# A change to a kernel

A Trainium2 kernel in raw Bass. Each change is traced through the code before it is run; then its result is given, and at the end why.

## The inputs

From the reference program:

~~~python
D_MODEL = 1024
BATCH = 1
SEQ = 128
DEPTH = 2
DEC_BATCH = 1
DEC_SEQ = 512
PAST_LEN = 128
GRID_W = 64
Q_BLOCK = 128
ROPE_THETA = 10000.0
DIFF_HEADS = 4
DIFF_HEAD_DIM = 64
DIFF_V_DIM = 2 * DIFF_HEAD_DIM
DIFF_QK_WIDTH = DIFF_HEADS * 2 * DIFF_HEAD_DIM
DIFF_WIDTH = DIFF_HEADS * DIFF_V_DIM
GQA_HEADS = 8
GQA_KV_HEADS = 2
GQA_HEAD_DIM = 64
GQA_GROUP = GQA_HEADS // GQA_KV_HEADS
GQA_WIDTH = GQA_HEADS * GQA_HEAD_DIM
GQA_KV_WIDTH = GQA_KV_HEADS * GQA_HEAD_DIM
FOURIER_GROUPS = 4
FOURIER_GROUP_DIM = 128
FOURIER_WIDTH = FOURIER_GROUPS * FOURIER_GROUP_DIM
N_BRANCH = 3
BRANCH_WIDTH = 512
IN_SIZES = (DIFF_QK_WIDTH, DIFF_QK_WIDTH, DIFF_WIDTH, GQA_WIDTH, GQA_KV_WIDTH, GQA_KV_WIDTH,
            FOURIER_WIDTH, N_BRANCH * D_MODEL)
IN_COLS = sum(IN_SIZES)
PEER_HEADS = 8
PEER_KEYS = 128
PEER_EXPERTS = PEER_KEYS * PEER_KEYS
PEER_QUERY_DIM = 128
PEER_HALF = PEER_QUERY_DIM // 2
PEER_TOPK = 16
PEER_CHUNK = 128
DEEPNORM_ALPHA = (2 * DEPTH) ** 0.25
def setup_inputs(seed: int = 0) -> dict:
    key = jax.random.key(seed)
    ks = jax.random.split(key, 24)
    def nrm(k, shape, scale):
        return jax.random.normal(k, shape, jnp.float32) * scale
    d = D_MODEL
    return {
        'x_prompt': nrm(ks[0], (BATCH, SEQ, d), 1.0),
        'x_sample': nrm(ks[1], (DEC_BATCH, DEC_SEQ, d), 1.0),
        'cache_diff_k': nrm(ks[2], (DEC_BATCH, DEPTH, PAST_LEN, DIFF_HEADS, 2 * DIFF_HEAD_DIM), 1.0),
        'cache_diff_v': nrm(ks[3], (DEC_BATCH, DEPTH, PAST_LEN, DIFF_HEADS, DIFF_V_DIM), 1.0),
        'cache_gqa_k': nrm(ks[4], (DEC_BATCH, DEPTH, PAST_LEN, GQA_KV_HEADS, GQA_HEAD_DIM), 1.0),
        'cache_gqa_v': nrm(ks[5], (DEC_BATCH, DEPTH, PAST_LEN, GQA_KV_HEADS, GQA_HEAD_DIM), 1.0),
        'c': nrm(ks[6], (DEC_BATCH, d), 1.0),
        'c_ctx': nrm(ks[7], (d,), 1.0),
        'w_mod': nrm(ks[8], (DEPTH, d, 6 * d), 0.5 * d ** -0.5),
        'b_mod': nrm(ks[9], (DEPTH, 6 * d), 0.01),
        'w_in': nrm(ks[10], (DEPTH, d, IN_COLS), d ** -0.5),
        'diff_lam': nrm(ks[11], (DEPTH, 4, DIFF_HEAD_DIM), 0.1),
        'diff_norm_g': 1.0 + nrm(ks[12], (DEPTH, DIFF_V_DIM), 0.01),
        'q_norm_g': 1.0 + nrm(ks[13], (DEPTH, GQA_HEAD_DIM), 0.01),
        'k_norm_g': 1.0 + nrm(ks[14], (DEPTH, GQA_HEAD_DIM), 0.01),
        'w_branch': nrm(ks[15], (DEPTH, N_BRANCH, BRANCH_WIDTH, d), DEEPNORM_BETA * BRANCH_WIDTH ** -0.5),
        'w_out': nrm(ks[16], (DEPTH, d, d), DEEPNORM_BETA * d ** -0.5),
        'ln_g': 1.0 + nrm(ks[17], (DEPTH, 2, d), 0.01),
        'ln_b': nrm(ks[18], (DEPTH, 2, d), 0.01),
        'peer_wq': nrm(ks[19], (DEPTH, d, PEER_HEADS * PEER_QUERY_DIM), d ** -0.5),
        'peer_subkeys': nrm(ks[20], (DEPTH, PEER_HEADS, 2, PEER_KEYS, PEER_HALF), PEER_HALF ** -0.5),
        'peer_u': nrm(ks[21], (DEPTH, PEER_EXPERTS, d), d ** -0.5),
        'peer_v': nrm(ks[22], (DEPTH, PEER_EXPERTS, d), DEEPNORM_BETA),
    }
def setup_inputs(seed=0):
    import zlib
    import numpy as np
    out = dict(_drawn_inputs(seed))
    spreads = {}
    factors = {'cache_diff_k': 7.599,
     'cache_diff_v': 7.265,
     'cache_gqa_k': 8.0,
     'cache_gqa_v': 8.0,
     'b_mod': 3.993,
     'diff_lam': 8.0,
     'diff_norm_g': 8.0,
     'q_norm_g': 8.0,
     'k_norm_g': 5.68}
    for name, (base, spread) in spreads.items():
        noise = np.random.default_rng([zlib.crc32(name.encode()), seed]).standard_normal(out[name].shape)
        drawn = base * np.exp(spread * noise) if base else spread * noise
        out[name] = __import__('jax').numpy.asarray(drawn.astype(out[name].dtype))
    for name, factor in factors.items():
        out[name] = (out[name] * factor).astype(out[name].dtype)
    return out
~~~

## The kernel

This version passes the check below. Parts that the changes do not touch are left out, as marked.

~~~python
from contextlib import ExitStack
import concourse.bass as bass
from concourse import mybir
from concourse.alu_op_type import AluOpType as ALU
F32 = mybir.dt.float32
F32R = mybir.dt.float32r
U32 = mybir.dt.uint32
ACT = mybir.ActivationFunctionType
AX = mybir.AxisListType
P = 128
D = 1024
KC = D // P
LAYERS = 2
NT = 5
# ... lines 15 to 25 left out
MOD1, GQ, KV, DQ, DK, DV, FZ, DFT, MOD2 = 0, 8, 10, 11, 13, 15, 17, 19, 21
# ... lines 27 to 33 left out
N_MOD = 24
N_COL = 6
# ... lines 36 to 41 left out
UNITS = 8
N_UNIT = NT * UNITS
TURN_GROUPS = 12
N_T = NT * TURN_GROUPS
# ... lines 46 to 55 left out
N_QUAD = ND * QUADS
N_SPLIT = 2 * NB
PARAM_DMAS = 4
EXPERTS = KEYS * KEYS
PHASES = 2 * NS
GB = 8
# ... lines 62 to 69 stand in the diff
          y, new_dk, new_dv, new_gk, new_gv, gate_matrix):
    ctx = ExitStack()
    with ctx:
        def sem(name):
            return ctx.enter_context(nc.semaphore(name))
        slab_floats = 53200
        slab_at = -(-nc.sbuf_base // 32) * 32
        ctx.enter_context(nc.sbuf_tensor("slab", [P, slab_floats], F32))
        def at(name, shape, offset, dt=F32):
            size = 1
            for s in shape:
                size *= s
            assert offset + size <= slab_floats, (name, offset, size)
            t = nc.alloc_sbuf_tensor_at(name, [P] + list(shape), dt, offset=slab_at + 4 * offset)
            return t, offset + -(-size // 8) * 8
        o = 0
        const, o = at("const", [NCONST], o)
        row_at = o
        row, o = at("row", [512], o)
        sidx, _ = at("sidx", [NS, P], row_at, U32)
        sgate, _ = at("sgate", [NS, P], row_at + NS * P)
# ... lines 91 to 97 stand in the diff
        std, o = at("std", [64], o)
        rstd, o = at("rstd", [64], o)
        lamw, o = at("lamw", [16], o)
        smx, o = at("smx", [2, 2], o)
        nbias, o = at("nbias", [2, 2], o)
        rsum, o = at("rsum", [2, 2], o)
# ... lines 104 to 108 left out
        hT, o = at("hT", [KC, T], o)
# ... lines 110 to 114 left out
        hT_lo, _ = at("hT_lo", [KC, T], ht_at, F32R)
        h_hi, _ = at("h_hi", [KC, T], x_at, F32R)
# ... lines 117 to 136 left out
        acs, _ = at("acs", [2, 2, 512], tmp_at)
        prob, t = at("prob", [2, 2, 640], tmp_at)
        wd, t = at("wd", [2, 640], t)
        pT, t = at("pT", [2, 2, 5, P], t)
        o = t
        mhi, t = at("mhi", [2, SLOT], ck_at, F32R)
# ... lines 143 to 155 stand in the diff
        gate1, _ = at("gate1", [2, D], tmp_at + 3840)
        mrow, _ = at("mrow", [1024], slab_floats - 1024)
        o = arena
        stg, o = at("stg", [2, NB, 2, 64], o)
        xn2, _ = at("xn2", [NT, D], arena)
# ... lines 161 to 182 left out
        hT_hi, o = at("hT_hi", [KC, TD], o, F32R)
# ... lines 184 to 197 left out
        ident = const[:, C_ID:C_ID + P]
        iota = const[:, C_IOTA:C_IOTA + P]
        ropec = const[:, C_ROPEC:C_ROPEC + P].rearrange("p (t f) -> p t f", t=4)
        ropes = const[:, C_ROPES:C_ROPES + P].rearrange("p (t f) -> p t f", t=4)
        PS = ctx.enter_context(nc.psum_tensor("PS", [P, 8 * 512], F32))
        def bank(b, a=0, e=512):
            return PS[:, b * 512 + a:b * 512 + e]
        def two_banks(b, n):
            return PS[:, b * 512:(b + 2) * 512].rearrange("p (b n) -> p b n", b=2)[:, :, 0:n]
        slot_full = [sem(f"slot_full{i}") for i in range(RING)]
        setup = sem("setup")
        ring_free = sem("ring_free")
        layer_free = sem("layer_free")
        params = sem("params")
# ... lines 212 to 217 stand in the diff
        col_full = sem("col_full")
        mod_ready = sem("mod_ready")
        diag_ready = sem("diag_ready")
        row_full = sem("row_full")
        row_ready = sem("row_ready")
# ... lines 223 to 237 left out
        lam_exp = sem("lam_exp")
        qcur_ready = sem("qcur_ready")
        s_full = sem("s_full")
        tail_full = sem("tail_full")
        mx_ready = sem("mx_ready")
        p_ready = sem("p_ready")
        w_ready = sem("w_ready")
        t_full = sem("t_full")
        pT_ready = sem("pT_ready")
        o_full = sem("o_full")
        o_ready = sem("o_ready")
        dn_ready = sem("dn_ready")
        br_full = sem("br_full")
        br_ready = sem("br_ready")
        x_away = sem("x_away")
        x_back = sem("x_back")
# ... lines 254 to 307 left out
        last_use = [(mod_full, N_MOD, k + 1) for k in range(8)]
        last_use += [(z_full, N_Z, 5 * (k + 1)) for k in range(11)]
        last_use += [(f1_full, N_F, N_F)] * 2
        last_use += [(mod_full, N_MOD, k + 1) for k in range(8, 24)]
# ... lines 312 to 317 left out
        last_use += [(q_full, N_Q, k + 1) for k in range(4)]
        last_use += [(q_full, N_Q, 4 + 2 * (k + 1)) for k in range(4)]
        assert len(last_use) == PEER
        def turn_group(u, m):
            return u if u < 4 else 4 + 2 * (u - 4) + m
# ... lines 323 to 330 stand in the diff
                sp.dma_start(ring[:, POSITION[n], :],
                             weights[bass.ds(l * PER_LAYER + n, 1)].rearrange("o p f -> (o p) f")
                             ).then_inc(slot_full[POSITION[n]], 16)
            with sp.Fori(0, LAYERS) as l:
                for n in range(PEER + RING):
# ... lines 336 to 381 left out
        def _(pool):
            pool.dma_start(const[:, :], consts).then_inc(setup, 16)
            pool.dma_start(x[:, :, :], x_in.rearrange("t p d -> p t d")).then_inc(setup, 16)
            pool.dma_start(cnd[:, :, :], cond.rearrange("p (k s) -> p k s", s=2)).then_inc(setup, 16)
# ... lines 386 to 442 left out
        def _(pe):
            mm = nc.tensor.matmul
            def group(out, pairs):
                for n, (a, b) in enumerate(pairs):
                    last = mm(out, a, b, start=(n == 0), stop=(n == len(pairs) - 1))
                return last
            def turn(out, in_):
                return nc.tensor.transpose(out, in_, ident)
            with pe.Fori(0, LAYERS) as l:
                def three(out, a_hi, a_lo, b_hi, b_lo, first, final):
                    mm(out, a_hi, b_hi, start=first, stop=False)
                    mm(out, a_hi, b_lo, start=False, stop=False)
                    return mm(out, a_lo, b_hi, start=False, stop=final)
# ... lines 456 to 472 stand in the diff
                    depth = 2 if part == 0 else NT
                    for t in tiles:
                        pe.wait_ge(xn_ready, layer_at(l, 10, 5 * part + t + 1))
                        for h in range(2):
                            j = 10 * part + 2 * t + h
                            if 2 * t + h >= 4:
                                pe.wait_ge(hT_ready, layer_at(l, N_HT, j - 3))
                            for c in range(4):
                                last = turn(bank(4 + j % 4, c * P, c * P + P), src[:, t % depth, (4 * h + c) * P:(4 * h + c + 1) * P])
# ... lines 482 to 484 left out
                def project(k):
                    pe.wait_ge(in_lo_ready, layer_at(l, N_IN, k + 1))
                    w_hi = in_hi[k % 2][:, :].rearrange("p (k n) -> p k n", k=KC)
                    w_lo = ring_lo[:, POSITION[GQ + k], :].rearrange("p (k n) -> p k n", k=KC)
                    for t in range(NT):
# ... lines 490 to 494 left out
                        for c in range(KC):
                            last = three(bank(j % 4, 0, 256), h_hi[:, c, t * P:t * P + P], hT_lo[:, c, t * P:t * P + P],
                                         w_hi[:, c, :], w_lo[:, c, :], c == 0, c == KC - 1)
                        last.then_inc(z_full, 1)
                tr = [0]
                def qk_turn(ins):
# ... lines 501 to 503 left out
                    for c, a in enumerate(ins):
                        last = turn(bank(4 + j % 2, c * P, c * P + P), a)
# ... lines 506 to 531 left out
                def dft_tokens(k):
                    if k >= 1:
                        pe.wait_ge(f1_ready, layer_at(l, N_F, k))
                    if k == 0:
                        for g in range(4):
                            b = 4 + g // 2
                            last = mm(bank(b, 256 * (g % 2), 256 * (g % 2) + 256), z[:, 1, 0, g * P:g * P + P],
                                      const[:, C_COS:C_COS + 256], start=True, stop=True)
                    else:
                        g = k - 1
                        for b in range(2):
# ... lines 543 to 545 left out
                            last = group(bank(4 + b), [(z[:, 1, 1 + t, g * P:g * P + P], w[:, t, :]) for t in range(4)])
                    last.then_inc(f1_full, 1)
                def dft_channels(k):
# ... lines 549 to 557 left out
                    group(bank(b), [(const[:, C_COS:C_COS + P], rc),
                                    (const[:, C_NSIN:C_NSIN + P], rs)]).then_inc(f2_full, 1)
# ... lines 560 to 564 left out
                pe.wait_ge(f2_ready, layer_at(l, N_F, N_F))
                def attend(t, nk):
                    base = l * N_UNIT + t * UNITS
                    base_t = l * N_T + t * TURN_GROUPS
                    k0 = 0 if nk == 1 else P
                    pe.wait_ge(qcur_ready, l * NT + t + 1)
# ... lines 571 to 577 stand in the diff
                        if nk == 5:
                            pieces = [(0, 512, 640), (0, 0, 512), (1, 384, 640), (1, 0, 384)]
                        for m, a, e in pieces:
                            r = slice(64 * m, 64 * m + 64)
                            if nk == 5 and (m, a) == (1, 0):
                                pe.wait_ge(tail_full, (l * (NT - 1) + t - 1) * UNITS + u + 1)
                            last = mm(PS[:, s0 + 640 * m + a:s0 + 640 * m + e], qcur[r, u, :],
                                      kT[r, kc, k0 + a:k0 + e], start=True, stop=True)
                            if nk == 5 and (m, a) == (0, 512):
                                last.then_inc(tail_full, 1)
                        last.then_inc(s_full, 1)
                    def turn_probs(u, m):
                        if m == 0:
                            pe.wait_ge(w_ready, base + u + 1)
                            if u >= 1:
                                pe.wait_ge(pT_ready, base_t + turn_group(u, 0))
# ... lines 594 to 600 stand in the diff
                        pe.wait_ge(pT_ready, base_t + turn_group(u, maps[-1]) + 1)
                        if u >= 1 or nk == 5:
                            pe.wait_ge(o_ready, base + u)
                        kt = [0] if nk == 1 else list(range(1, 6))
                        for m in maps:
                            c = slice(u * P, u * P + P) if u < 4 else slice(512 + 64 * m, 576 + 64 * m)
                            n = c.stop - c.start
                            last = group(bank(7, P + n * m, P + n * m + n),
                                         [(pT[:, u % 2, m, i, :], V[:, k, c]) for i, k in enumerate(kt)])
                        last.then_inc(o_full, 1)
# ... lines 611 to 621 stand in the diff
                            values(u - 1)
                    values(UNITS - 1)
                attend(0, 1)
                with pe.Fori(1, NT) as t:
                    attend(t, 5)
                for w in range(2):
                    pe.wait_ge(diag_ready, layer_at(l, 2, w + 1))
                    for s in range(2):
                        for h in range(2):
                            last = mm(bank(4 * w + 2 * s + h), const[:, C_ONE:C_ONE + P], diag[:, w, s, 4 * h:4 * h + 4, :],
# ... lines 632 to 635 left out
                for t in range(NT):
                    for h in range(2):
# ... lines 638 to 640 left out
                        for c in range(4):
                            last = turn(bank(j % 4, c * P, c * P + P), oall[:, t, (4 * h + c) * P:(4 * h + c + 1) * P])
                        last.then_inc(br_full, 1)
                pe.wait_ge(br_ready, layer_at(l, N_BR, N_BR))
                for n in range(3):
                    for half in range(2):
                        slot = MERGE + 6 * n + 3 * half
                        wb = ring[:, (slot + 1) % RING, :].rearrange("p (c n) -> p c n", c=4)
                        for dc in range(4):
# ... lines 650 to 653 left out
                            wg_hi = mhi[:, g % 2, :].rearrange("p (c n) -> p c n", c=KC)
                            wg_lo = ring_lo[:, split_slot(g) % RING, :].rearrange("p (c n) -> p c n", c=KC)
# ... lines 656 to 659 left out
                            for th in range(2):
                                ts = slice(th * TH, th * TH + TH)
                                for c in range(KC):
                                    three(bank(b + 2 + th, 0, TH), wg_hi[:, c, g0:g0 + P], wg_lo[:, c, g0:g0 + P],
                                          h_hi[:, c, ts], hT_lo[:, c, ts], c == 0, c == KC - 1)
                            if dc == 0:
                                wait_slot(pe, l, slot + 1)
                            for th in range(2):
                                ts = slice(th * TH, th * TH + TH)
                                src = [fT[:, c, ts] if n == 2 else brT[:, 4 * n + c, ts] for c in range(4)]
                                last = group(bank(b + th, 0, TH),
                                             [(wb[:, c, dc * P:dc * P + P], src[c]) for c in range(4)])
                            last.then_inc(mg_full, 1)
                pe.wait_ge(mg_done, layer_at(l, N_MG, N_MG - 1))
                for k in range(4):
                    pe.wait_ge(mlo_ready, layer_at(l, N_MSPLIT, 12 + k + 1))
                    w_hi = mhi[:, k % 2, :].rearrange("p (c n) -> p c n", c=KC)
                    w_lo = ring_lo[:, (OUT + k) % RING, :].rearrange("p (c n) -> p c n", c=KC)
                    for t in range(NT):
# ... lines 679 to 681 left out
                        for c in range(KC):
                            if j == 0:
                                pe.wait_ge(mT_lo_ready, layer_at(l, KC, c + 1))
                            last = three(bank(j % 4, 0, 256), mT_hi[:, c, t * P:t * P + P], mT_lo[:, c, t * P:t * P + P],
                                         w_hi[:, c, :], w_lo[:, c, :], c == 0, c == KC - 1)
# ... lines 687 to 690 left out
                def score_tile(t):
                    pe.wait_ge(qcur2_ready, l * NT + t + 1)
                    for h in range(HEADS):
                        for p in range(2):
                            r = slice(64 * p, 64 * p + 64)
                            last = mm(PS[:, 1024 * p + h * P:1024 * p + h * P + P], qcur2[r, h, :], keys[r, h, :],
                                      start=True, stop=True)
                    last.then_inc(sc_full, 1)
                def query(j, cols, w, toks):
                    if j >= 4:
                        pe.wait_ge(q_ready, layer_at(l, N_Q, j - 3))
                    for n, c0 in enumerate(cols):
                        size = toks.stop - toks.start
                        last = group(bank(4 + j % 4, n * size, n * size + size),
                                     [(w[:, c, c0:c0 + P], hT[:, c, toks]) for c in range(KC)])
                    last.then_inc(q_full, 1)
                for k in range(4):
                    wait_slot(pe, l, WQA + k)
                    w = ring[:, POSITION[WQA + k], :].rearrange("p (c n) -> p c n", c=KC)
# ... lines 710 to 715 left out
                for k in range(4):
                    wait_slot(pe, l, WQB + k)
                    w = ring[:, POSITION[WQB + k], :].rearrange("p (c n) -> p c n", c=KC)
# ... lines 719 to 721 left out
                for t in range(NS):
                    for h in range(2):
                        for c in range(4):
                            last = turn(bank(4 + 2 * t + h, c * P, c * P + P), hT[:, 4 * h + c, t * P:t * P + P])
# ... lines 726 to 729 left out
                def expand_tile(t, final=False):
                    pe.wait_ge(idx_ready, l * ND + t + 1)
                    for n in range(3):
                        last = turn(bank(4, n * P, n * P + P), idx[:, n, :])
# ... lines 734 to 736 left out
                    with pe.Fori(0, P // 16) as i:
                        for u in range(4):
                            pe.wait_ge(oh_ready, l * N_QUAD + t * QUADS + i * 4 + (u + 1))
                            for k in range(4):
                                last = mm(bank(4 + u, k * P, k * P + P), ohA[:, u, k, :], ohB[:, u % 2, k, :],
# ... lines 742 to 748 left out
                def up(b, s, wait_gelu=True):
                    uh = ring_hi[:, s, :].rearrange("p (c j n) -> p c j n", c=KC, j=2)
                    ul = ring_lo[:, s, :].rearrange("p (c j n) -> p c j n", c=KC, j=2)
                    for j in range(2):
                        if wait_gelu:
                            pe.wait_ge(gelu_ready, l * (2 * NB) + b * 2 + (j - 1))
                        for c in range(KC):
                            last = three(bank(j, 0, TD), uh[:, c, j, :], ul[:, c, j, :],
                                         hT_hi[:, c, :], hT_lo[:, c, D0:T], c == 0, c == KC - 1)
                        last.then_inc(h_full, 1)
                def down(b, s, par, first=False, final=False):
# ... lines 760 to 762 left out
                    for n in range(2 * ND):
                        t, dh = n // 2, n % 2
                        for j in range(2):
                            last = three(bank(2 + n), W_hi[:, par, j, t * P:t * P + P],
# ... lines 767 to 792 left out
                split_wait(2 * NB - 2)
                down(NB - 2, 2, 0)
                split_wait(2 * NB - 1)
                down(NB - 1, 3, 1, final=True)
        @block.scalar
# ... lines 798 to 804 stand in the diff
                def root(k, n, n0=0):
                    act.wait_ge(var_ready, layer_at(l, N_STD, k + 1))
                    A(std[:, n0:n], var[:, n0:n], ACT.Sqrt).then_inc(std_ready, 1)
                def modulate(part, tiles):
                    for t in tiles:
                        s = 0 if t == 0 else 1
                        for h in range(2):
                            j = 10 * part + 2 * t + h
                            act.wait_ge(xT_full, layer_at(l, N_HT, j + 1))
                            for c in range(4):
                                k = 4 * h + c
                                q = 24 * part + k
                                last = A(hT[:, k, t * P:t * P + P], bank(4 + j % 4, c * P, c * P + P), ACT.Identity,
                                         bias=modc[:, q, s:s + 1], scale=modc[:, q + 8, s:s + 1])
                            last.then_inc(hT_ready, 1)
                def mod_rows(slots, n, src):
# ... lines 821 to 829 stand in the diff
                def in_slot_hi(k):
                    if k < N_IN:
                        wait_slot(act, l, GQ + k)
                        nc.scalar.copy(in_hi[k % 2][:, :], ring[:, POSITION[GQ + k], :]).then_inc(in_hi_ready, 1)
                in_slot_hi(0)
# ... lines 835 to 841 left out
                def project(k):
                    for t in range(NT):
                        j = 5 * k + t
                        act.wait_ge(z_full, layer_at(l, N_Z, j + 1))
                        src = bank(j % 4, 0, 256)
                        if k < 2:
                            dst = z[:, 0, t, :].rearrange("p (c v d) -> p c v d", c=4, v=2)[:, :, k, :]
                            last = nc.scalar.copy(dst, src.rearrange("p (c d) -> p c d", c=4))
                        elif k == 2:
                            nc.scalar.copy(zk[:, t, :], src[:, 0:P])
                            last = nc.scalar.copy(V[:, t, 512:640], src[:, P:256])
                        else:
# ... lines 854 to 856 left out
                            last = nc.scalar.copy(dst, src)
# ... lines 858 to 860 left out
                def qk_out(dst, n):
                    j = tr[0]
                    act.wait_ge(tr_full, layer_at(l, N_TR, j + 1))
                    src = bank(4 + j % 2, 0, n * P)
                    if dst.ndim == 3:
                        src = src.rearrange("p (c n) -> p c n", c=n)
                    nc.scalar.copy(dst, src).then_inc(tr_ready, 1)
# ... lines 868 to 887 left out
                def dft_out1(k):
                    act.wait_ge(f1_full, layer_at(l, N_F, k + 1))
                    nc.scalar.copy(acs[:, k % 2, :, :].rearrange("p a n -> p (a n)"),
                                   PS[:, 2048:3072]).then_inc(f1_ready, 1)
                def dft_out2(k):
                    act.wait_ge(f2_full, layer_at(l, N_F, k + 1))
                    src = bank(6 + k % 2)
                    if k == 0:
                        nc.scalar.copy(fT[:, :, 0:P], src.rearrange("p (g n) -> p g n", g=4)).then_inc(f2_ready, 1)
                    else:
                        nc.scalar.copy(fT[:, k - 1, P:T], src).then_inc(f2_ready, 1)
# ... lines 899 to 903 left out
                def attend(t, nk):
                    base = l * N_UNIT + t * UNITS
                    base_t = l * N_T + t * TURN_GROUPS
                    w = nk * P
                    cols = slice(0, P) if nk == 1 else bass.ds(t * P, P)
                    nc.scalar.copy(qcur[:, :, :], qT[:, :, cols]).then_inc(qcur_ready, 1)
                    def exps(u):
                        act.wait_ge(mx_ready, base + u + 1)
                        if u >= 2:
                            act.wait_ge(t_full, base_t + turn_group(u - 2, 0 if u < 6 else 1) + 1)
                        s0 = 1536 * (u % 2)
                        for m in range(2):
                            last = A(prob[:, u % 2, m, 0:w], PS[:, s0 + m * 640:s0 + m * 640 + w], ACT.Exp,
                                     bias=nbias[:, u % 2, m:m + 1], scale=SCALE, accum_out=rsum[:, u % 2, m:m + 1])
                        last.then_inc(p_ready, 1)
                    def probs_out(u, m):
                        act.wait_ge(t_full, base_t + turn_group(u, m) + 1)
                        if u >= 2 and m == 0:
# ... lines 922 to 939 stand in the diff
                    attend(t, 5)
                for w, dst in enumerate((gate1, gate2)):
                    act.wait_ge(row_full, layer_at(l, 2, w + 1))
                    nc.scalar.copy(dst[:, :, :].rearrange("p s n -> p (s n)"),
                                   PS[:, 2048 * w:2048 * w + 2048]).then_inc(row_ready, 1)
# ... lines 945 to 947 left out
                for t in range(NT):
                    for h in range(2):
                        j = 2 * t + h
                        act.wait_ge(br_full, layer_at(l, N_BR, j + 1))
                        nc.scalar.copy(brT[:, 4 * h:4 * h + 4, t * P:t * P + P],
                                       bank(j % 4).rearrange("p (c n) -> p c n", c=4)).then_inc(br_ready, 1)
# ... lines 954 to 961 left out
                for j in range(N_MG):
# ... lines 963 to 965 left out
                    A(sg[:, j % 2, :].rearrange("p (h n) -> p h n", h=2), two_banks(4 * (j % 2) + 2, TH),
# ... lines 967 to 980 left out
                for j in range(4):
                    act.wait_ge(q_full, layer_at(l, N_Q, j + 1))
                    nc.scalar.copy(qT2[:, 2 * j:2 * j + 2, 0:P],
                                   bank(4 + j, 0, 256).rearrange("p (h n) -> p h n", h=2)).then_inc(q_ready, 1)
# ... lines 985 to 988 left out
                def copy_scores(t):
                    act.wait_ge(sc_full, l * NT + t + 1)
                    nc.scalar.copy(score[:, :, :].rearrange("p s n -> p (s n)"), PS[:, 0:2048]).then_inc(score_ready, 1)
                def pick_tile(t):
                    query_tile(t + 1)
                    act.wait_ge(best_ready, l * NT + t + 1)
                    A(pw[:, :, :], pv[:, :, :], ACT.Exp).then_inc(exp_ready, 1)
                    copy_scores(t + 1)
                def expand_tile(t, first=False, final=False):
# ... lines 998 to 1000 left out
                    A(pw[:, :, :], pv[:, :, :], ACT.Exp).then_inc(exp_ready, 1)
                    act.wait_ge(idxT_full, l * ND + t + 1)
                    nc.scalar.copy(idxT[:, :, :].rearrange("p a n -> p (a n)"), bank(4, 0, 3 * P)).then_inc(idxT_ready, 1)
                    if not final:
                        copy_scores(t + (NS + 1))
                    for half in range(2):
# ... lines 1007 to 1009 left out
                        with act.Fori(0, 4) as i:
                            for u in range(4):
                                act.wait_ge(quad_full, l * N_QUAD + t * QUADS + i * 4 + (16 * half + u + 1))
                                nc.scalar.copy(st[:, :, bass.ds(i * 16 + 4 * u, 4)],
                                               bank(4 + u).rearrange("p (t j) -> p j t", t=4)).then_inc(quad_ready, 1)
# ... lines 1015 to 1019 left out
                    nc.scalar.copy(used, const[:, 0:1]).then_inc(tile_expanded, 1)
# ... lines 1021 to 1024 left out
                for j in range(4, N_Q):
                    act.wait_ge(q_full, layer_at(l, N_Q, j + 1))
                    nc.scalar.copy(qT2[:, j - 4, P:T], bank(4 + j % 4)).then_inc(q_ready, 1)
                for t in range(NS):
                    for h in range(2):
                        act.wait_ge(htok_full, layer_at(l, 2 * NS, 2 * NS))
                        nc.scalar.copy(hT[:, 4 * h:4 * h + 4, t * P:t * P + P],
                                       bank(4 + 2 * t + h).rearrange("p (c n) -> p c n", c=4)).then_inc(htok_ready, 1)
# ... lines 1033 to 1045 left out
                def gelu(b, buf_wait=True):
                    for j in range(2):
# ... lines 1048 to 1050 left out
                        A(act_g[:, j, :], bank(j, 0, TD), ACT.Gelu).then_inc(gelu_ready, 1)
# ... lines 1052 to 1056 left out
                def picked_gelu(s):
                    act.wait_ge(picked_ready, layer_at(l, NS, s + 1))
                    A(weight[:, :], picked[:, :], ACT.Gelu).then_inc(picked_act, 1)
# ... lines 1060 to 1083 left out
                gelu(NB - 1)
                weight_hi(NB - 1, 1)
                root(6, NT)
        @block.vector
        def _(dve):
# ... lines 1089 to 1094 stand in the diff
                dve.drain()
            copy(lamw[:, 8:10], const[:, 0:2]).then_inc(layer_free, 1)
            dve.drain()
            nc.vector.memset(lamw[:, 10:11], 0.0).then_inc(acc_taken, 1)
            with dve.Fori(0, LAYERS) as l:
                def root_wait(k):
                    dve.wait_ge(std_ready, layer_at(l, N_STD, k + 1))
                def statistics(src, tiles=range(NT)):
                    for t in tiles:
                        for h in range(2):
                            nc.vector.bn_stats(stats[:, t, h, :], src[:, t, 512 * h:512 * h + 512])
# ... lines 1106 to 1124 left out
                def post_norm(src, rows_sb, tiles):
                    for t in tiles:
                        stt(x[:, t, :], src[:, t, :], mv[:, t, 0:1], rows_sb[:, 0, :], ALU.subtract, ALU.mult)
# ... lines 1128 to 1142 left out
                copy(lamw[:, 6:7], const[:, bass.ds(l * 2 + (C_LAM + 1), 1)])
                dve.drain()
                tt(lamw[:, 4:5], lamw[:, 4:5], const[:, bass.ds(l * 2 + C_LAM, 1)], ALU.add)
                dve.drain()
                ts_(lamw[:, 5:6], lamw[:, 4:5], -1.0, None, ALU.mult)
                dve.wait_ge(col_full, layer_at(l, N_COL, 2))
                cols = PS[:, 0:64].rearrange("p (q s) -> p q s", s=2)
# ... lines 1150 to 1197 left out
                def attend(t, nk):
                    base = l * N_UNIT + t * UNITS
                    base_t = l * N_T + t * TURN_GROUPS
                    w = nk * P
                    tile_rows = oall[:, 0, :] if nk == 1 else oall[:, bass.ds(t, 1), :].rearrange("p o d -> p (o d)")
                    def maxima(u):
                        dve.wait_ge(s_full, base + u + 1)
                        s0 = 1536 * (u % 2)
                        s = PS[:, s0:s0 + 1280].rearrange("p (m n) -> p m n", m=2)[:, :, 0:w]
# ... lines 1207 to 1209 left out
                    def weights_of(u):
                        b = u % 2
                        dve.wait_ge(p_ready, base + u + 1)
                        if u >= 4:
                            nc.vector.reciprocal(rinv[:, u % 4, :], rsum[:, b, :]).then_inc(w_ready, 1)
                            return
                        nc.vector.reciprocal(rinv[:, u % 4, :], rsum[:, b, :])
                        dve.drain()
                        tt(rneg[:, b:b + 1], rinv[:, u % 4, 1:2], lamw[:, 5:6], ALU.mult)
                        dve.drain()
                        ts_(prob[:, b, 1, 0:w], prob[:, b, 1, 0:w], rneg[:, b:b + 1], None, ALU.mult)
                        dve.drain()
                        if u >= 2:
                            dve.wait_ge(t_full, base_t + u - 1)
                        stt(wd[:, b, 0:w], prob[:, b, 0, 0:w], rinv[:, u % 4, 0:1], prob[:, b, 1, 0:w],
                            ALU.mult, ALU.add).then_inc(w_ready, 1)
                    def outputs(u):
                        dve.wait_ge(o_full, base + u + 1)
                        if u < 4:
                            last = copy(tile_rows[:, u * P:u * P + P], bank(7, P, 2 * P))
                        else:
                            for m in range(2):
                                c = 512 + (4 * m + u - 4) * 64
                                last = ts_(tile_rows[:, c:c + 64], bank(7, P + 64 * m, P + 64 * m + 64),
                                           rinv[:, u % 4, m:m + 1], None, ALU.mult)
                        last.then_inc(o_ready, 1)
                    maxima(0)
                    if nk == 5:
                        dve.wait_ge(col_full, l * N_COL + t + 2)
# ... lines 1239 to 1247 stand in the diff
                    dve.drain()
                attend(0, 1)
                with dve.Fori(1, NT) as t:
                    attend(t, 5)
                for w, q in ((0, 16), (1, 40)):
                    for s in range(2):
                        last = tt(diag[:, w, s, :, :], ident.unsqueeze(1).broadcast_to([P, KC, P]),
                                  modc[:, q:q + 8, s:s + 1].broadcast_to([P, KC, P]), ALU.mult)
# ... lines 1256 to 1278 left out
                def merged_lo(c):
                    dve.wait_ge(mT_hi_ready, layer_at(l, KC, c + 1))
# ... lines 1281 to 1304 left out
                for j in range(N_OUT):
# ... lines 1306 to 1309 left out
                    tt(otmp[:, j % 2, :], bank(j % 4, 0, 256), gate1[:, s, cols], ALU.mult)
                    dve.drain()
                    stt(x_mix[:, t, cols], x_mix[:, t, cols], ALPHA, otmp[:, j % 2, :], ALU.mult, ALU.add).then_inc(out_done, 1)
# ... lines 1313 to 1331 left out
                scores = score
                def pick(t, gates, expanded=None):
                    dve.wait_ge(score_ready, l * NT + t + 1)
                    nc.vector.memset(pm[:, :], 0.0)
                    for s in range(16):
                        nc.vector.max(sv[:, s, 0:8], scores[:, s, :])
# ... lines 1338 to 1341 left out
                    for s in range(16):
                        nc.vector.match_replace(work[:, s, :], sv[:, s, 0:8], scores[:, s, :], LOWEST)
                        nc.vector.max_index(si[:, s, 0:8], sv[:, s, 0:8], scores[:, s, :])
# ... lines 1345 to 1395 left out
                for t in range(NS):
                    pick(t, sgate[:, t, :])
                    ts_(idx[:, 0, :], idx[:, 0, :], float(KEYS), const[:, bass.ds(l + C_BASE, 1)], ALU.mult, ALU.add)
# ... lines 1399 to 1426 left out
                def weigh(b, u, turn):
                    dve.drain()
                    dve.wait_ge(g_loaded[u], 16 * (l * (NB // 2) + turn + 1))
# ... lines 1430 to 1436 left out
                def rows_of(phase, turn, c):
                    s = phase // 2
                    dve.wait_ge(got_full[c % GB], 16 * (l * (N_GATHER // GB) + turn * (PER_TURN // GB) + (c // GB + 1)))
                    buf = got[:, c % GB, :]
                    if phase % 2 == 0:
                        hs = hT[:, :, s * P:s * P + P]
                        b3 = buf.rearrange("p (c n) -> p c n", c=KC)
# ... lines 1444 to 1497 left out
                for n in range(2 * ND):
                    t, dh = n // 2, n % 2
                    last = tt(mixed[:, t, 512 * dh:512 * dh + 512], bank(2 + n), gate2[:, 1, 512 * dh:512 * dh + 512], ALU.mult)
# ... lines 1501 to 1513 left out
                copy(lamw[:, 8:10], const[:, 0:2]).then_inc(layer_free, 1)
def constants(np):
    f = np.float64
    n = np.arange(P)
    ang = 2 * np.pi * ((n[:, None] * n[None, :]) % P) / P
    cos, sin = np.cos(ang) / np.sqrt(f(P)), np.sin(ang) / np.sqrt(f(P))
    tok = np.arange(4 * P)
    freq = np.float32(10000.0) ** (-np.arange(16, dtype=np.float32) / np.float32(16))
    pos = np.concatenate([(tok // 64)[:, None] * freq, (tok % 64)[:, None] * freq], -1).astype(np.float32)
    rc = np.cos(pos.astype(f)).reshape(4, P, 32).transpose(1, 0, 2).reshape(P, P)
    rs = np.sin(pos.astype(f)).reshape(4, P, 32).transpose(1, 0, 2).reshape(P, P)
    lam = []
    for layer in range(LAYERS):
# ... lines 1527 to 1534 stand in the diff
    ang = 2 * np.pi * ((m[:, None] * m[None, :]) % (4 * P)) / (4 * P)
    dft = [(g(ang) / np.sqrt(f(4 * P))).astype(np.float32).reshape(4, P, 4 * P).transpose(1, 0, 2).reshape(P, SLOT)
           for g in (np.cos, np.sin)]
    return table, dft
def weight_stream(np, w_mod, w_in, w_branch, w_out, peer_wq, peer_subkeys, peer_u, peer_v, dft):
    out = np.zeros((LAYERS, PER_LAYER, P, SLOT), np.float32)
    def columns(w, c0, width=256):
        return w[:, c0:c0 + width].reshape(-1, P, width).transpose(1, 0, 2).reshape(P, -1)
    for l in range(LAYERS):
        s = out[l]
        for k in range(24):
            s[MOD1 + k if k < 8 else MOD2 + k - 8] = columns(w_mod[l], 256 * k)
# ... lines 1547 to 1560 left out
        u = peer_u[l].reshape(P, NB, 2, KC, P).transpose(1, 4, 3, 2, 0).reshape(NB, P, SLOT)
# ... lines 1562 to 1567 left out
def build(nc):
    def dram(name, shape, kind):
        return nc.dram_tensor(name, shape, F32, kind=kind).ap()
    ins = {n: dram(n, s, "ExternalInput") for n, s in (
        ("weights", (LAYERS * PER_LAYER, P, SLOT)), ("u_rows", (LAYERS * EXPERTS, D)),
        ("v_rows", (LAYERS * EXPERTS, D)), ("consts", (P, NCONST)), ("x_in", (NT, P, D)),
        ("cond", (P, 2 * KC)), ("bcol", (LAYERS, P, 48)), ("rows", (LAYERS, 512)),
# ... lines 1575 to 1581 left out
def layouts(np, i):
    c = np.ascontiguousarray
    table, dft = constants(np)
    rows = np.concatenate([i["diff_lam"].reshape(LAYERS, 256), i["q_norm_g"], i["k_norm_g"], i["diff_norm_g"]], 1)
    b = i["b_mod"]
    return {
        "weights": weight_stream(np, i["w_mod"], i["w_in"], i["w_branch"], i["w_out"], i["peer_wq"],
# ... lines 1589 to 1592 left out
        "x_in": np.concatenate([i["x_prompt"].reshape(1, P, D), i["x_sample"].reshape(4, P, D)], 0),
        "cond": c(np.stack([i["c_ctx"], i["c"][0]], -1).reshape(KC, P, 2).transpose(1, 0, 2).reshape(P, 2 * KC)),
        "bcol": c(b.reshape(LAYERS, 48, P).transpose(0, 2, 1)),
        "rows": rows,
        "lnrows": c(np.stack([i["ln_g"], i["ln_b"]], 2).reshape(LAYERS * 2, 2, D)),
        "cache_k": np.concatenate([i["cache_diff_k"][0].reshape(LAYERS, P, 512),
                                   i["cache_gqa_k"][0].reshape(LAYERS, P, P)], -1),
        "cache_v": np.concatenate([i["cache_diff_v"][0].reshape(LAYERS, P, 512),
                                   i["cache_gqa_v"][0].reshape(LAYERS, P, P)], -1),
    }
def kernel(**inputs):
    import numpy as np
    import concourse.bacc as bacc
    from concourse.bass_utils import run_bass_kernel_spmd
    arrays = layouts(np, {k: np.asarray(v) for k, v in inputs.items()})
# ... lines 1608 to 1614 left out
~~~

## The check

Each version is built for the chip and then run in the instruction-level simulator with its race detector on. The run must end, and the outputs must be finite and agree with the reference within bounds. A version can fail by a data race, a semaphore race, a deadlock, NaN or inf, wrong values, a read of memory that it has not written, or a refusal by the build. The simulator fills memory that was never written with NaN and refuses most reads of bytes that still belong to an earlier tile. The race detector takes semaphore waits and drains, with what follows from them, as order. Queue order serves between TensorE's matmuls and transposes, except in the row-tile case below; on another engine it does not order a compute instruction's write after an earlier compute instruction's read, whatever the distance. It also counts as data races, when nothing orders them, two engines on one PSUM bank and 32-partition quadrant, reads included; two matmuls from different row tiles of one tiling mode into one bank and quadrant; and two Pool instructions in which different Q7 cores both read or both write the same 16 partitions, the cores being counted from each operand's start partition. A wait on an engine's compute instruction covers its earlier compute instructions. Most reads of SBUF or PSUM bytes last written under another tensor's name are refused, padding included.

## Change 1, to the kernel above

~~~diff
--- before.py
+++ after.py
@@ -62,8 +62,8 @@
 PER_TURN = 16
 TURNS = P // PER_TURN
 N_GATHER = PHASES * P
-C_ID, C_IOTA, C_COS, C_SIN, C_NSIN, C_ROPEC, C_ROPES, C_ONE, C_LAM, C_BASE = 0, 128, 256, 384, 512, 640, 768, 896, 1024, 1028
-NCONST = 1030
+C_ID, C_IOTA, C_COS, C_SIN, C_NSIN, C_ROPEC, C_ROPES, C_ONE, C_LAM, C_BASE, C_SEL = 0, 128, 256, 384, 512, 640, 768, 896, 1024, 1028, 1030
+NCONST = 1032
 def layer_at(l, per_layer, n):
     return l * per_layer + n
 def trunk(nc, weights, u_rows, v_rows, consts, x_in, cond, bcol, rows, lnrows, cache_k, cache_v, x_wait,
@@ -91,7 +91,7 @@
         bc, o = at("bc", [48], o)
         modc, o = at("modc", [48, 2], o)
         cnd, o = at("cnd", [KC, 2], o)
-        cnds, o = at("cnds", [KC, 2], o)
+        cnds, o = at("cnds", [KC, 32], o)
         stats, o = at("stats", [NT, 2, 6], o)
         mv, o = at("mv", [NT, 2], o)
         var, o = at("var", [64], o)
@@ -143,13 +143,13 @@
         assert t <= tmp_at + 3840
         sg, t = at("sg", [2, T], tmp_at + 3840 + 2 * D)
         mtmp, t = at("mtmp", [T], t)
-        otmp, t = at("otmp", [2, 256], t)
         oall, _ = at("oall", [NT, D], z_at)
         mT, _ = at("mT", [KC, T], z_at)
         brT, _ = at("brT", [8, T], q_at)
         diag, t = at("diag", [2, 2, KC, P], k_at)
         x_mix, t = at("x_mix", [NT, D], k_at)
         lnr, t = at("lnr", [2, D], t)
+        otmp, t = at("otmp", [2, 256], t)
         assert t <= f_at
         mT_lo, _ = at("mT_lo", [KC, T], z_at, F32R)
         mT_hi, _ = at("mT_hi", [KC, T], q_at, F32R)
@@ -212,6 +212,7 @@
         ln1_rows = sem("ln1_rows")
         ln2_rows = sem("ln2_rows")
         kv_stored = sem("kv_stored")
+        cond_clear = sem("cond_clear")
         cond_ready = sem("cond_ready")
         mod_full = sem("mod_full")
         mrow_ready = sem("mrow_ready")
@@ -323,8 +324,10 @@
         def split_slot(g):
             return OUT + g - 12 if g >= 12 else MERGE + 3 * (g // 2) + 2 * (g % 2)
         def turned(u, m):
-            b = 3 * (u % 2)
-            return (bank(6), bank(b, 0, P)) if m == 0 else (bank(b + 2), bank(b + 1, 0, P))
+            if m == 0:
+                return bank(6).rearrange("p (a n) -> p a n", a=2), bank(7, 0, P)
+            high = PS[:, 1024:1024 + 2 * 1536].rearrange("p (a n) -> p a n", a=2)[:, :, 256:512]
+            return high, bank(7, 2 * P, 3 * P)
         @block.sync
         def _(sp):
             def load(l, n):
@@ -456,17 +459,20 @@
                 def modulation(slot, out, extra=0):
                     wait_slot(pe, l, slot, extra)
                     w = ring[:, slot % RING, :].rearrange("p (k n) -> p k n", k=KC)
-                    group(out, [(cnds[:, c, :], w[:, c, :]) for c in range(KC)]).then_inc(mod_full, 1)
+                    for c in range(KC):
+                        g = c % 4
+                        last = mm(out[32 * g:32 * g + 32, :], cnds[:, c, :], w[:, c, :], start=(c < 4), stop=(c >= 4))
+                    last.then_inc(mod_full, 1)
                 def mod_columns(n, out):
                     pe.wait_ge(mrow_ready, n)
                     for k in range(8):
-                        last = mm(out[:, 2 * k:2 * k + 2], mrow[0:2, k * P:k * P + P], ident[0:2, 0:2],
+                        last = mm(out[:, 2 * k:2 * k + 2], mrow[:, k * P:k * P + P], const[:, C_SEL:C_SEL + 2],
                                   start=True, stop=True)
                     last.then_inc(col_full, 1)
                 pe.wait_ge(cond_ready, 1)
                 pe.wait_ge(acc_taken, l + 1)
                 for k in range(8):
-                    modulation(MOD1 + k, PS[0:2, 256 * k:256 * k + 256])
+                    modulation(MOD1 + k, PS[:, 256 * k:256 * k + 256])
                 for n in range(2):
                     mod_columns(layer_at(l, N_COL, n + 1), bank(0, 16 * n, 16 * n + 16))
                 def ln_turn(part, src, tiles):
@@ -571,7 +577,6 @@
                     def scores(u):
                         if u >= 2:
                             pe.wait_ge(p_ready, base + u - 1)
-                            pe.wait_ge(pT_ready, base_t + turn_group(u - 2, 0 if u < 6 else 1) + 1)
                         kc = u if u < 4 else 4
                         s0 = 1536 * (u % 2)
                         pieces = [(0, 0, P), (1, 0, P)]
@@ -594,7 +599,8 @@
                         src = wd[:, u % 2, :] if u < 4 else prob[:, u % 2, m, :]
                         four, fifth = turned(u, m)
                         for k in range(nk):
-                            last = turn(four[:, k * P:k * P + P] if k < 4 else fifth, src[:, k * P:k * P + P])
+                            last = turn(four[:, k // 2, (k % 2) * P:(k % 2) * P + P] if k < 4 else fifth,
+                                        src[:, k * P:k * P + P])
                         last.then_inc(t_full, 1)
                     def values(u):
                         maps = range(1 if u < 4 else 2)
@@ -611,11 +617,12 @@
                     scores(0)
                     if nk == 5:
                         for k in range(4):
-                            modulation(MOD2 + k, PS[0:2, 1536 + 256 * k:1792 + 256 * k], t - 1)
+                            modulation(MOD2 + k, PS[:, 1536 + 256 * k:1792 + 256 * k], t - 1)
                         mod_columns(l * N_COL + t + 2, bank(6, 0, 16))
+                    scores(1)
                     for u in range(UNITS):
-                        if u + 1 < UNITS:
-                            scores(u + 1)
+                        if u + 2 < UNITS:
+                            scores(u + 2)
                         for m in range(1 if u < 4 else 2):
                             turn_probs(u, m)
                         if u >= 1:
@@ -798,7 +805,8 @@
         def _(act):
             A = nc.scalar.activation
             act.wait_ge(setup, 48)
-            A(cnds[:, :, :], cnd[:, :, :], ACT.Silu).then_inc(cond_ready, 1)
+            act.wait_ge(cond_clear, 1)
+            A(cnds[:, :, 0:2], cnd[:, :, :], ACT.Silu).then_inc(cond_ready, 1)
             used = lamw[:, 11:12]
             nc.scalar.copy(used, const[:, 0:1]).then_inc(tile_expanded, 1)
             with act.Fori(0, LAYERS) as l:
@@ -821,9 +829,9 @@
                     act.wait_ge(mod_full, slots)
                     if n is not None:
                         act.wait_ge(col_full, n)
-                    nc.scalar.copy(mrow[0:2, :], src).then_inc(mrow_ready, 1)
+                    nc.scalar.copy(mrow[:, :], src).then_inc(mrow_ready, 1)
                 for n in range(2):
-                    mod_rows(layer_at(l, N_MOD, 4 * n + 4), layer_at(l, N_COL, n) if n else None, PS[0:2, 1024 * n:1024 * n + 1024])
+                    mod_rows(layer_at(l, N_MOD, 4 * n + 4), layer_at(l, N_COL, n) if n else None, PS[:, 1024 * n:1024 * n + 1024])
                 root(0, NT)
                 act.wait_ge(lam_sum, l + 1)
                 A(lamw[:, 2:4], lamw[:, 0:2], ACT.Exp).then_inc(lam_exp, 1)
@@ -922,18 +930,18 @@
                             act.wait_ge(o_full, base + u - 1)
                         four, fifth = turned(u, m)
                         if nk == 1:
-                            nc.scalar.copy(pT[:, u % 2, m, 0, :], four[:, 0:P]).then_inc(pT_ready, 1)
+                            nc.scalar.copy(pT[:, u % 2, m, 0, :], four[:, 0, 0:P]).then_inc(pT_ready, 1)
                         else:
-                            nc.scalar.copy(pT[:, u % 2, m, 0:4, :].rearrange("p k n -> p (k n)"), four)
+                            nc.scalar.copy(pT[:, u % 2, m, 0:4, :].rearrange("p (a k) n -> p a (k n)", a=2), four)
                             nc.scalar.copy(pT[:, u % 2, m, 4, :], fifth).then_inc(pT_ready, 1)
                     exps(0)
                     if nk == 5:
-                        mod_rows(l * N_MOD + 8 + t * 4, l * N_COL + t + 1, PS[0:2, 1536:2560])
+                        mod_rows(l * N_MOD + 8 + t * 4, l * N_COL + t + 1, PS[:, 1536:2560])
                     for u in range(UNITS):
+                        if u + 1 < UNITS:
+                            exps(u + 1)
                         for m in range(1 if u < 4 else 2):
                             probs_out(u, m)
-                        if u + 1 < UNITS:
-                            exps(u + 1)
                     act.wait_ge(o_full, base + UNITS)
                 attend(0, 1)
                 with act.Fori(1, NT) as t:
@@ -1089,6 +1097,7 @@
             tt, ts_, copy = nc.vector.tensor_tensor, nc.vector.tensor_scalar, nc.vector.tensor_copy
             stt = nc.vector.scalar_tensor_tensor
             reduce = nc.vector.tensor_reduce
+            nc.vector.memset(cnds[:, :, :], 0.0).then_inc(cond_clear, 1)
             dve.wait_ge(setup, 48)
             for _ in range(2):
                 nc.vector.memset(lamw[:, 10:11], 0.0).then_inc(ring_free, 1)
@@ -1239,9 +1248,9 @@
                         tt(modc[:, bass.ds(t * 8 + 8, 8), :], bank(6, 0, 16).rearrange("p (q s) -> p q s", s=2),
                            bc[:, bass.ds(t * 8 + 8, 8)].unsqueeze(2).broadcast_to([P, 8, 2]), ALU.add)
                     for u in range(UNITS):
-                        weights_of(u)
                         if u + 1 < UNITS:
                             maxima(u + 1)
+                        weights_of(u)
                         if u >= 1:
                             outputs(u - 1)
                     outputs(UNITS - 1)
@@ -1527,8 +1536,9 @@
         init = 0.8 - 0.6 * np.exp(-0.3 * layer)
         lam += [init, 1.0 - init]
     base = [layer * EXPERTS for layer in range(LAYERS)]
+    sel = np.eye(32)[:, 0:2]
     parts = [np.eye(P), np.tile(n, (P, 1)), cos, sin, -sin, rc, rs, np.ones((P, P)), np.tile(lam, (P, 1)),
-             np.tile(base, (P, 1))]
+             np.tile(base, (P, 1)), np.tile(sel, (4, 1))]
     table = np.concatenate(parts, 1).astype(np.float32)
     assert table.shape[1] == NCONST
     m = np.arange(4 * P)
~~~

### Trace

1. The diff, hunk by hunk.
- Constants: `C_SEL` at columns 1030:1032, `NCONST` 1032.
- `cnds` grows from [KC, 2] to [KC, 32].
- `otmp` moves from behind `mtmp` to behind `lnr`.
- New semaphore `cond_clear`.
- `turned`: m=0 gives bank 6 and bank 7 [0:128]; m=1 gives a strided view in banks 2 and 5, and bank 7 [256:384].
- `modulation` splits the eight chunks over four quadrants; `mod_columns` sums them with `C_SEL`; outputs cover 128 partitions.
- `scores` loses its `pT_ready` wait.
- `turn_probs` indexes `four` in three dims.
- TensorE issues `scores(1)` before the loop, `scores(u + 2)` inside it.
- ScalarE waits on `cond_clear`, writes `cnds[:, :, 0:2]`, copies all of `mrow`.
- `probs_out` copies reshaped; `exps(u + 1)` moves ahead of `probs_out`.
- VectorE clears `cnds`; `maxima(u + 1)` moves ahead of `weights_of(u)`.
- Host table gains `sel`.

2. Table and `cnds`. The width is 1030 + 2 = 1032, equal to `NCONST`. The memset carries `cond_clear`, ScalarE waits for 1 before the Silu, and TensorE waits on `cond_ready`. Columns 2:32 are therefore zero at the first read. Growth is 240 floats; the totals for the slab and for `assert t <= f_at` with `otmp` cannot be formed, because the defining lines are left out.

3. `modulation`. Chunk c goes to quadrant c % 4; c = 0..3 carry `start`, c = 4..7 accumulate. The Trainium skill, "PSUM — Partial Sum Buffer", states that a first matmul clears the written-bits of the bank only on the quadrants it writes, so the four groups are independent. They are column tiles of one row tile, with M = 32 and outputs at 0, 32, 64, 96. Slots k = 0 and 1 share bank 0, but slot 0 is complete before slot 1 clears bits, and data stays. `mrow` receives 128 written partitions; `sel` picks rows 0 and 1 of each quadrant and sums four partials. The arithmetic holds.

4. PSUM map in `attend`. Even units: `s0 = 0`, columns 0..1279, banks 0, 1 and the first half of 2. Odd units: `s0 = 1536`, columns 1536..2815, banks 3, 4 and half of 5. The view `high` covers 1024 + 256..511 = 1280..1535 (bank 2) and 2560 + 256..511 = 2816..3071 (bank 5). These bytes lie outside both score areas, but in the same banks. Bank 7 holds the m=0 fifth at 0:128, values at 128:256, the m=1 fifth at 256:384.

5. `scores(1)` against the modulation rows, nk = 5, first met at l = 0, t = 1. TensorE order: `scores(0)`, four `modulation` calls into `PS[:, 1536:2560]`, `mod_columns`, `scores(1)`. `mod_columns` starts with `pe.wait_ge(mrow_ready, n)`, n = 0·6 + 1 + 2 = 3, raised by the ScalarE copy out of `PS[:, 1536:2560]`. That wait orders `scores(1)` after the read.

6. Deadlock? `scores(u + 2)` waits `p_ready >= base + u + 1`, that is `exps(u)`. `exps(u)` needs `maxima(u)` and, for u ≥ 2, the turns of u − 2, issued in an earlier trip. VectorE trip u runs `maxima(u + 1)`, needing `scores(u + 1)` from TensorE trip u − 1, then `weights_of(u)`, needing `exps(u)`. `turn_probs(u, 0)` needs `w_ready` of u and, for u = 5, `pT_ready >= base_t + 6`, which is `probs_out(4, 1)`; ScalarE issues that after `exps(5)`, which needs `maxima(5)` and the turn of unit 3. Every edge points backwards, so no cycle forms.

7. `nbias` and `rsum`. `maxima(u + 1)` writes slot (u + 1) % 2 of `nbias` (lines 1207 to 1209 are left out), last read by `exps(u − 1)`; `weights_of(u − 1)` waited `p_ready >= base + u` earlier on VectorE. `exps(u + 1)` writes `rsum` and `prob` slot (u + 1) % 2 after `t_full` of unit u − 1, whose turn waited on `w_ready`. Both reuses are ordered.

8. Bank 7, tile t = 1, base = 8, base_t = 12. Trip u = 1 on TensorE: `scores(3)`, `turn_probs(1, 0)`, `values(0)`. The turn writes `bank(7, 0, P)`, then raises `t_full` to 14. `values(0)` waits only `pe.wait_ge(pT_ready, base_t + turn_group(u, maps[-1]) + 1)` = 13, the copy of unit 0, and `o_ready >= 8`; it then writes `bank(7, P, 2P)`. ScalarE `probs_out(1, 0)` waits `t_full >= 14`; the `o_full` wait applies only `if u >= 2 and m == 0`. Its second copy reads `fifth`, bank 7 [0:128], on all 128 partitions. Is that read ordered with the matmuls of `values(0)`? ScalarE's other waits before it are in `exps(2)`: `mx_ready >= 11`, from `maxima(2)`, which VectorE issues in trip 1 before `outputs(0)`, and `t_full >= 13`. None follows `o_full`. TensorE does not wait for `pT_ready >= 14` until trip 2. The ScalarE read and the TensorE write into bank 7 are unordered. In the earlier layout the fifth went to `bank(b, 0, P)`, bank 3 for this unit, and ScalarE never read bank 7 here.

9. Bank 7, later trips. `turn_probs(2, 0)` writes bank 7 [0:128] after `w_ready >= 11` and `pT_ready >= 14`. `weights_of(2)` follows `outputs(0)` on VectorE, which covers that read. `probs_out(2, 0)` waits `o_full >= 9`, which is `values(0)`, while `values(1)` raises 10: the same gap as step 8. `outputs(1)` on VectorE reads `bank(7, P, 2 * P)` after `o_full >= 10`, with `probs_out(2, 0)` free to read bank 7 beside it.

10. Does anything come sooner, in `attend(0, 1)`? With nk = 1 scores lie at 0..127 and 640..767 (banks 0, 1), or banks 3, 4 for odd units. Turns write only `four[:, 0, 0:P]`: bank 6, or bank 2 for m=1, which no score touches. Bank 2 reuse: `turn_probs(5, 1)` follows the wait `pT_ready >= 6`. `scores(1)` after `scores(0)` writes another bank from both row tiles in separate banks (1536 in bank 3, 2176 in bank 4). `scores(2)` waits for `exps(0)`. This tile shows no conflict.

11. Banks 2 and 5, nk = 5, u = 4. `turn_probs(4, 1)` has no wait of its own and writes 1280..1535 and 2816..3071. `scores(6)` was issued just before into banks 0 to 2, and `maxima(6)` may read bank 2 once `s_full` rises and `weights_of(4)` has passed; `exps(5)` reads bank 5 with TensorE having waited only for `exps(4)`. These are further conflicts between two engines on one bank. The removed `pT_ready` wait also leaves `scores(7)` writing bank 5 unordered with `probs_out(4, 1)`.

12. Weighing. The build depends on space totals that cannot be formed; the printed operands are legal in shape, and no wait cycle was found. The check counts two engines on one bank and quadrant as a data race even at disjoint columns. The first such pair is `values(0)` against `probs_out(1, 0)` on bank 7 at l = 0, t = 1, unordered on every schedule, with steps 9 and 11 behind it. The forecast is a data race by PSUM bank conflict.

Verdict before the run: it fails with a data race (chance of passing: 3 in 100).

### Result

The version failed with a data race.

~~~text
PsumBankConflict: PSUM bank conflict (core 0): Activation READ(PS) and the earlier PE WRITE(PS) both use PSUM bank 7, partitions 0-31, and nothing orders them: the earlier instruction is PE instruction #1667 and engine Activation is only synchronized with PE instructions through #1662.
Prior Instruction I-7539 :  PE Matmult out=[dt.float32@PS_set+3712:[[4096, 128], [1, 128]]] in=[dt.float32@V_79_set+3200:[[3840, 128], [1, 128]], dt.float32@pT_92_set+512:[[2560, 128], [1, 128]]] start_tensor_calc=False stop_tensor_calc=True tile_size=(128, 128) tile_position=(0, 0)  update:S[o_full]++1
Current Instruction I-11597 : ACT TensorCopy out=[dt.float32@pT_92_set+1792:[[2560, 128], [1, 128]]] in=[dt.float32@PS_set+3584:[[4096, 128], [1, 128]]]  update:S[pT_ready]++1
~~~

## Trying a fix

Step 8 found it: PE #1667, `values(0)` at PS 3712, and the Activation read at 3584 share bank 7, with PE known only through #1662. A repair must order every bank 7 hand-over and keep turns off banks 2 and 5, which step 11 shows are equally exposed.

~~~diff
--- before.py
+++ after.py
@@ -325,8 +325,5 @@
             return OUT + g - 12 if g >= 12 else MERGE + 3 * (g // 2) + 2 * (g % 2)
         def turned(u, m):
-            if m == 0:
-                return bank(6).rearrange("p (a n) -> p a n", a=2), bank(7, 0, P)
-            high = PS[:, 1024:1024 + 2 * 1536].rearrange("p (a n) -> p a n", a=2)[:, :, 256:512]
-            return high, bank(7, 2 * P, 3 * P)
+            return bank(6).rearrange("p (a n) -> p a n", a=2), bank(7, 0, P)
         @block.sync
         def _(sp):
@@ -595,6 +592,6 @@
                         if m == 0:
                             pe.wait_ge(w_ready, base + u + 1)
-                            if u >= 1:
-                                pe.wait_ge(pT_ready, base_t + turn_group(u, 0))
+                        if u >= 1:
+                            pe.wait_ge(pT_ready, base_t + turn_group(u, m))
                         src = wd[:, u % 2, :] if u < 4 else prob[:, u % 2, m, :]
                         four, fifth = turned(u, m)
@@ -605,5 +602,5 @@
                     def values(u):
                         maps = range(1 if u < 4 else 2)
-                        pe.wait_ge(pT_ready, base_t + turn_group(u, maps[-1]) + 1)
+                        pe.wait_ge(pT_ready, base_t + turn_group(min(u + 1, UNITS - 1), 1) + 1)
                         if u >= 1 or nk == 5:
                             pe.wait_ge(o_ready, base + u)
~~~

`values(u)` now follows the copies of unit u + 1, and each turn follows the previous copy. `w_ready` covers the older `outputs` read before bank 7 is turned into again. Scores keep banks 0 to 5 alone and stay two units ahead. The awaited copies need only scores and turns already issued, so no cycle appears. What remains is a hidden fault elsewhere, likely the 128-partition `mrow` or moved `otmp` meeting a left-out tensor. Chance of passing: 83 in 100.

The patched version passed the check.

The patched version passed, so the waits on bank 7 and the use of bank 6 for both maps hold together; no run tested a hunk alone, and it was not run on a chip. The patch cures the fault. It gives up the separate m = 1 area and the overlap of that turn with the m = 0 copy. At nk = 1 the longer wait in `values` is more than bank 7 needs. Two phrases of the forecast are too wide. "Scores keep banks 0 to 5 alone": `modulation` also writes `PS[:, 1536:2560]`, banks 3 and 4. "need only scores and turns already issued": `probs_out(u + 1, 0)` also waits for `values(u - 1)`, which is issued by then. The plan's "must" for banks 2 and 5 is also too strict: the version before the change turned the m = 1 map into those banks, and its waits ordered them.

## Why change 1 failed

The Trainium skill, "PSUM — Partial Sum Buffer", gives the rule: two engines may not use one bank and quadrant at once, even at disjoint columns. The change moved `fifth` into bank 7, and no wait orders ScalarE's copy of it with the matmuls of `values(u - 1)`. Before the change `fifth` lay in `bank(b, 0, P)` for m = 0 and in `bank(b + 1, 0, P)` for m = 1, so within `attend` bank 7 passed only between `values` and `outputs`, and the `pT_ready` wait in `scores` kept later scores behind the copies from their banks.

On a chip an overlap raises a collision error and can corrupt the read (not run).

The trace in hindsight. Step 8 decided it and named the reported pair; its values 8, 11, 12, 13 and 14 recount.

Step 11 is false in one pair: "`maxima(6)` may read bank 2 once `s_full` rises and `weights_of(4)` has passed". `outputs(3)` stands between them and waits for `o_full >= base + 4` from `values(3)`, issued after `turn_probs(4, 1)`, so that write is ordered. The unordered partner of `maxima(6)` in bank 2 is the read in `probs_out(4, 1)` (not run). The two bank 5 conflicts hold by the code (not run).

Step 2 left the space totals open; the build accepted them. Step 7 rested on left-out lines for `nbias`. The patched version keeps the modulation of step 3 and the scores issued two units ahead.

To carry over. When a change moves a PSUM result into free columns of a bank already in use, list every other engine's access to that bank in the same 32-partition quadrants and find the wait that orders each pair, since disjoint columns give no protection. Check the first trips, where a wait such as the one under `if u >= 2` does not apply, and the later trips too, where that wait may count only an older result, as in step 9.
